# A change to a kernel

A Trainium2 kernel in raw Bass. Each change is traced through the code before it is run; then its result is given, and at the end why.

## The inputs

From the reference program:

~~~python
D_MODEL = 1024
BATCH = 1
SEQ = 512
DEPTH = 2
GRID_W = 64
CTX_LEN = 256
HEAD_DIM = 64
NA_HEADS = 4
NA_WIN_R = 8
NA_WIN_C = 16
ML_HEADS = 4
ML_CONV = 3
ML_CHUNK = 128
MLA_HEADS = 8
MLA_NOPE = 64
MLA_ROPE = 32
MLA_V = 64
Q_LORA = 384
KV_LORA = 256
NA_W = NA_HEADS * HEAD_DIM
ML_W = ML_HEADS * HEAD_DIM
MLA_W = MLA_HEADS * MLA_V
D_MIX = NA_W + ML_W + MLA_W
D_FF = -(-8 * D_MODEL // (3 * 256)) * 256
ROPE_BASE = 10000.0
EPS = 1e-6
Q_BLOCK = 128
NA_SCALE = HEAD_DIM ** -0.5
MLA_SCALE = (MLA_NOPE + MLA_ROPE) ** -0.5
IN_SPLITS = (NA_W, NA_W, NA_W, ML_W, ML_W, ML_W, ML_W, 4 * ML_HEADS, Q_LORA, KV_LORA, MLA_ROPE)
IN_OFFSETS = tuple(sum(IN_SPLITS[:i + 1]) for i in range(len(IN_SPLITS) - 1))
D_IN = sum(IN_SPLITS)
kernel_name = 'hybrid_na_mlstm_mla_dit_block'
_drawn_inputs = setup_inputs
def setup_inputs(seed: int = 0) -> dict:
    key = jax.random.key(seed)
    ks = jax.random.split(key, 24)
    D = D_MODEL
    def nrm(k, shape, s):
        return jax.random.normal(k, shape, jnp.float32) * s
    lin = jnp.linspace(3.0, 6.0, ML_HEADS, dtype=jnp.float32)
    zer = jnp.zeros((ML_HEADS,), jnp.float32)
    gate_base = jnp.concatenate([zer, lin, zer, lin])[None, :]
    return {
        'x': nrm(ks[0], (BATCH, SEQ, D), 1.0),
        'c': nrm(ks[1], (BATCH, D), 1.0),
        'ctx': nrm(ks[2], (BATCH, CTX_LEN, D), 1.0),
        'c_ctx': nrm(ks[3], (D,), 1.0),
        'w_mod': nrm(ks[4], (DEPTH, D, 6 * D), 0.5 * D ** -0.5),
        'b_mod': nrm(ks[5], (DEPTH, 6 * D), 0.02),
        'g_mix': 1.0 + nrm(ks[6], (DEPTH, D), 0.05),
        'g_ffn': 1.0 + nrm(ks[7], (DEPTH, D), 0.05),
        'w_in': nrm(ks[8], (DEPTH, D, D_IN), D ** -0.5),
        'b_gate': gate_base + nrm(ks[9], (DEPTH, 4 * ML_HEADS), 0.1),
        'na_qk_gain': 1.0 + nrm(ks[10], (DEPTH, 2, HEAD_DIM), 0.05),
        'na_rpb': nrm(ks[11], (DEPTH, NA_HEADS, 2 * NA_WIN_R - 1, 2 * NA_WIN_C - 1), 0.2),
        'ml_conv_w': nrm(ks[12], (DEPTH, ML_CONV, 2 * ML_W), ML_CONV ** -0.5),
        'ml_conv_b': nrm(ks[13], (DEPTH, 2 * ML_W), 0.02),
        'ml_head_gain': 1.0 + nrm(ks[14], (DEPTH, ML_HEADS, HEAD_DIM), 0.05),
        'mla_gq': 1.0 + nrm(ks[15], (DEPTH, Q_LORA), 0.05),
        'mla_gkv': 1.0 + nrm(ks[16], (DEPTH, KV_LORA), 0.05),
        'w_uq': nrm(ks[17], (DEPTH, Q_LORA, MLA_HEADS * (MLA_NOPE + MLA_ROPE)), Q_LORA ** -0.5),
        'w_ukv': nrm(ks[18], (DEPTH, KV_LORA, MLA_HEADS * (MLA_NOPE + MLA_V)), KV_LORA ** -0.5),
        'mla_qk_gain': 1.0 + nrm(ks[19], (DEPTH, 2, MLA_NOPE + MLA_ROPE), 0.05),
        'w_out': nrm(ks[20], (DEPTH, D_MIX, D), D_MIX ** -0.5),
        'w_ffn_in': nrm(ks[21], (DEPTH, D, 2 * D_FF), D ** -0.5),
        'w_ffn_out': nrm(ks[22], (DEPTH, D_FF, D), D_FF ** -0.5),
    }
def setup_inputs(seed=0):
    import zlib
    import numpy as np
    out = dict(_drawn_inputs(seed))
    spreads = {}
    factors = {'g_mix': 6.633,
     'na_qk_gain': 8.0,
     'na_rpb': 8.0,
     'ml_conv_b': 36.826,
     'ml_head_gain': 8.0,
     'mla_gq': 8.0,
     'mla_gkv': 8.0,
     'mla_qk_gain': 8.0}
    for name, (base, spread) in spreads.items():
        noise = np.random.default_rng([zlib.crc32(name.encode()), seed]).standard_normal(out[name].shape)
        drawn = base * np.exp(spread * noise) if base else spread * noise
        out[name] = __import__('jax').numpy.asarray(drawn.astype(out[name].dtype))
    for name, factor in factors.items():
        out[name] = (out[name] * factor).astype(out[name].dtype)
    return out
~~~

## The kernel

This version passes the check below. Parts that the changes do not touch are left out, as marked.

~~~python
import concourse.bass as bass
from concourse import mybir
from contextlib import ExitStack
import numpy as np
D_MODEL, SEQ, CTX_LEN, DEPTH = 1024, 512, 256, 2
TOK = CTX_LEN + SEQ
GRID_W, HEAD_DIM = 64, 64
NA_HEADS, NA_WIN_R, NA_WIN_C = 4, 8, 16
ML_HEADS, ML_CHUNK = 4, 128
MLA_HEADS, NOPE, ROPE, V_DIM = 8, 64, 32, 64
QK_DIM = NOPE + ROPE
Q_LORA, KV_LORA = 384, 256
# ... lines 13 to 15 left out
P = 128
KT = D_MODEL // P
TT = TOK // P
CT = CTX_LEN // P
NG = 4 * ML_HEADS
NDR = 2 * NA_WIN_R - 1
NDC = 2 * NA_WIN_C - 1
NEG = -1.0e30
# ... lines 24 to 30 stand in the diff
FF_IN, FF_OUT = [], []
_u = FF0
for _n in FF_GROUPS:
    FF_IN.append(_u)
    FF_OUT.append(_u + 2 * _n)
    _u += 2 * _n + KT
UNITS = _u
RAW = 4
MODU = 12
MODC = 2 * MODU
# ... lines 41 to 47 stand in the diff
C_CONV = 70
C_HG = 86
C_CQ, C_CKV = 88, 91
C_MQ, C_MK = 93, 94
# ... lines 52 to 56 left out
def build(nc, x_t, c_t, w_mod, w_stream, cols, rpb, c_f32, c_rope, c_gate, c_dir, out):
    fp32, fp32r, bf16 = mybir.dt.float32, mybir.dt.float32r, mybir.dt.bfloat16
    ALU, ACT, AX = mybir.AluOpType, mybir.ActivationFunctionType, mybir.AxisListType
    es = ExitStack()
    with es:
        def sb(name, shape, dt=fp32, stack=es):
            return stack.enter_context(nc.sbuf_tensor(name, shape, dt))
        def sem(name):
            return es.enter_context(nc.semaphore(name))
        xres = sb("xres", [P, KT, TOK])
        hhi = sb("hhi", [P, KT, TOK], fp32r)
        hlo = sb("hlo", [P, KT, TOK], fp32r)
# ... lines 69 to 72 left out
        ident = consts[:, 0:P]
        ones = consts[:, P:2 * P]
        ones2 = consts[:, 2 * P:3 * P]
        band = consts[:, 3 * P:3 * P + 256]
# ... lines 77 to 82 stand in the diff
        amix = sb("amix", [P, DEPTH, 2, KT, 2])
        cin = sb("cin", [P, KT, 2])
        csil = sb("csil", [P, KT, 32])
        eps = sb("eps", [P, 1])
        stat = sb("stat", [P, 2, 8])
        psum = es.enter_context(nc.psum_tensor("psum", [P, 8 * 512], fp32))
        def bank(n):
            return psum[:, 512 * n:512 * n + 512]
# ... lines 91 to 126 left out
        def ma_scope(a):
            d = dict(cqhi=a("cqhi", [P, 3, TOK], fp32r), cqlo=a("cqlo", [P, 3, TOK], fp32r),
                     ckhi=a("ckhi", [P, 2, TOK], fp32r), cklo=a("cklo", [P, 2, TOK], fp32r),
                     kr=a("krraw", [P, TOK]), sqk=a("masqk", [P, TOK]), sqq=a("masqq", [P, TOK]),
# ... lines 131 to 137 stand in the diff
                     rec=a("marec", [P, TOK]), of=a("maof", [P, TOK]))
            return d
        def ff_scope(a):
            return dict(uhi=a("uhi", [P, 8, TOK], fp32r), ulo=a("ulo", [P, 8, TOK], fp32r),
                        sa=a("ffsa", [P, 2, TOK]), uf=a("ffuf", [P, 2, TOK]))
        RNG, NRM, NA, ML, MA, FF = (scope(f) for f in (ring_scope, norm_scope, na_scope, ml_scope, ma_scope, ff_scope))
        mrow = RNG["row"]
        dirm = mrow[:, 0:2 * P]
        xin = [sem(f"xin{k}") for k in range(KT)]
# ... lines 147 to 152 left out
        w_used = sem("w_used")
# ... lines 154 to 165 left out
        out_done = sem("out_done")
        sq2, rs2 = sem("head_squares"), sem("head_rsqrt")
        bias_ps, bias_ev, o_ps = sem("bias_ps"), sem("bias_ev"), sem("o_ps")
        ml_t, ml_a, ml_d = sem("ml_tensor"), sem("ml_scalar"), sem("ml_vector")
        ma_t, ma_a, ma_d = sem("ma_tensor"), sem("ma_scalar"), sem("ma_vector")
        bank_full = [sem(f"bank_full{i}") for i in range(4)]
        bank_free = [sem(f"bank_free{i}") for i in range(4)]
        k_proj, q_proj, k_sq, q_sq = sem("k_projected"), sem("q_projected"), sem("k_squares"), sem("q_squares")
        k_r, q_r, k_t, q_t = sem("k_rsqrt"), sem("q_rsqrt"), sem("k_scaled"), sem("q_scaled")
# ... lines 175 to 180 stand in the diff
            for g, n in enumerate(FF_GROUPS):
                if j < at + n:
                    return FF_IN[g] - FF0 + 2 * (j - at)
# ... lines 184 to 188 left out
        def u0(l, off):
            return l * UNITS + off
# ... lines 191 to 194 left out
        def ranges(full):
            return [(CTX_LEN, TOK), (0, CTX_LEN)] if full else [(CTX_LEN, TOK)]
# ... lines 197 to 241 left out
        def lat_x(l, h, i):
            return TT * (MLA_HEADS * l + h) + i + 1
        def lat_back(l, h, i, n):
            at = lat_steps(l) * h + i - n
            return (at // lat_steps(l), at % lat_steps(l)) if at >= 0 else None
        def ring_order():
            order = []
            for l in range(DEPTH):
                full, n = l < DEPTH - 1, lat_steps(l)
                for h in range(-2, MLA_HEADS + 1):
                    now, nxt, nxt2 = 0 <= h < MLA_HEADS, 0 <= h + 1 < MLA_HEADS, 0 <= h + 2 < MLA_HEADS
# ... lines 253 to 282 stand in the diff
        Q_PS = psum[:, 512 * 3:512 * 3 + TOK]
        AV_BANK = 7
        XQ, CQ = slice(0, SEQ), slice(SEQ, TOK)
        def o_rows(h):
            return slice(64 * (h % 2), 64 * (h % 2) + 64), slice(64 - 64 * (h % 2), 128 - 64 * (h % 2))
# ... lines 288 to 290 left out
        def v_pairs(x):
            return x[:, 2:8, :].rearrange("p k t -> p (k t)").rearrange("p (j t n) -> p j t n", j=MLA_HEADS // 2, t=TT)
# ... lines 293 to 365 left out
        def _(act):
            A = nc.scalar.activation
            chain, hi_next, nph, smalls = [0], [0], [0], [0]
            def seq(ins):
                chain[0] += 1
                ins.then_inc(act_chain, 1)
                act.wait_ge(act_chain, chain[0])
# ... lines 373 to 378 left out
            def his(upto):
                while hi_next[0] < min(upto, DEPTH * UNITS):
                    hi(hi_next[0], hi_next[0], first=hi_next[0] < 2)
                    hi_next[0] += 1
            def barrier(next_unit):
                his(next_unit + 2)
                nph[0] += 1
                act.drain().then_inc(act_phase, 1)
                act.wait_ge(pe_phase, nph[0])
                act.wait_ge(dve_phase, nph[0])
# ... lines 389 to 571 left out
            def latent_act(l, full):
                n, scale = lat_steps(l), QK_DIM ** -0.5
                G = lambda h: MLA_HEADS * l + h
                qw = TOK if full else SEQ
                rk, rq = MA["r"][:, 0, :], MA["r"][:, 1, :]
                def filled(*name):
                    at = RINGS[(l,) + name]
                    act.wait_ge(bank_full[at % 4], at // 4 + 1)
                    return bank(RING_BANKS[at % 4]), at % 4
                def probs(h, i):
# ... lines 582 to 586 left out
                    back = lat_back(l, h, i, 3)
# ... lines 588 to 593 left out
                    A(MA["phi"][:, s % 3, :], src, ACT.Exp, scale=scale).then_inc(bank_free[b], 1)
                def v_hi(t):
                    src, b = filled("v", t)
                    v = src.rearrange("p (j a n) -> p j a n", j=MLA_HEADS // 2, a=2)
                    A(v_heads(hhi, t, 0), v[:, :, 0, :], ACT.Copy)
                    A(v_heads(hhi, t, 1), v[:, :, 1, :], ACT.Copy).then_inc(ma_v, 1)
                def k_square(h):
# ... lines 601 to 607 stand in the diff
                        act.wait_ge(k_lo, G(h))
                    for x, (c0, c1) in enumerate(((CTX_LEN, TOK), (0, CTX_LEN))):
                        src, b = filled("sumk", h, x)
                        A(rk[:, c0:c1], src[:, 0:c1 - c0], ACT.Ln, bias=eps[:, 0:1], scale=1.0 / QK_DIM).then_inc(bank_free[b], 1)
                    act.wait_ge(bank_free[b], RINGS[l, "sumk", h, 1] // 4 + 1)
                    A(rk, rk, ACT.Exp, scale=-0.5).then_inc(k_r, 1)
                def q_rsqrt(h):
                    if G(h):
                        act.wait_ge(q_lo, G(h))
                    for x, cs in enumerate((XQ, CQ) if full else (XQ,)):
                        src, b = filled("sumq", h, x)
                        A(rq[:, cs], src[:, 0:cs.stop - cs.start], ACT.Ln, bias=eps[:, 0:1],
                          scale=1.0 / QK_DIM).then_inc(bank_free[b], 1)
                    act.wait_ge(bank_free[b], RINGS[l, "sumq", h, 1 if full else 0] // 4 + 1)
                    A(rq[:, 0:qw], rq[:, 0:qw], ACT.Exp, scale=-0.5).then_inc(q_r, 1)
                def k_round(h):
                    act.wait_ge(k_t, G(h) + 1)
                    A(MA["khi"][0:96, h % 2, :], rk[0:96, :], ACT.Copy).then_inc(k_hi, 1)
                def q_round(h):
                    act.wait_ge(q_t, G(h) + 1)
                    A(MA["qhi"][0:96, h % 2, 0:qw], rq[0:96, 0:qw], ACT.Copy).then_inc(q_hi, 1)
# ... lines 629 to 688 stand in the diff
                                row(h + 1, 1)
            def ff_act(l, full):
                q0 = 0 if full else CTX_LEN
# ... lines 692 to 711 left out
            for l in range(DEPTH):
# ... lines 713 to 715 left out
                barrier(u0(l, NA_QK))
                for pr in range(2):
                    na_pair(l, pr, full)
                    barrier(u0(l, NA_QK) + 2 * pr + 2)
                    att_act(NA, l, "na", (2 * pr, 2 * pr + 1), 1.0)
                    barrier(u0(l, NA_QK) + 2 * pr + 2)
                his(u0(l, ML_G))
                barrier(u0(l, ML_G))
                ml_act(l, full)
# ... lines 725 to 731 stand in the diff
                his(u0(l, FF0) + 2)
                ff_act(l, full)
                barrier(u0(l + 1, 0))
        @block.tensor
        def _(pe):
            mm = nc.tensor.matmul
            nph, nfill = [0], [0]
            def barrier():
                nph[0] += 1
                pe.drain().then_inc(pe_phase, 1)
                pe.wait_ge(act_phase, nph[0])
                pe.wait_ge(dve_phase, nph[0])
            def mm3(dst, ah, al, bh, bl, first, last):
                mm(dst, ah, bh, start=first, stop=False)
                mm(dst, ah, bl, start=False, stop=False)
                return mm(dst, al, bh, start=False, stop=last)
            def unit(u):
                pe.wait_ge(lo_done, u + 1)
                return whi[:, u % 2, :], wlo[:, u % 2, :]
            def feature_unit(u, pair, rr, srch=None, srcl=None, m=P, nk=KT, at=0, done=True, tiles=None, last=None):
                srch, srcl = (hhi, hlo) if srch is None else (srch, srcl)
                wh, wl = whi[:, u % 2, :], wlo[:, u % 2, :]
# ... lines 754 to 875 left out
                def inverse(h, s, b, blk, qt, nk):
                    pe.wait_ge(s_rs, s + 1)
                    if b >= 2:
                        pe.wait_ge(o_lo, b - 1)
                    mm(bank(6 + b % 2)[:, 256 + P * qt:256 + P * qt + P], ones, S["dg"][:, s % 2, :],
                       start=True, stop=True).then_inc(inv_ps, 1)
# ... lines 882 to 1048 left out
            def latent_pe(l, full):
                n = lat_steps(l)
                G = lambda h: MLA_HEADS * l + h
# ... lines 1052 to 1058 left out
                def scores(h, i):
# ... lines 1060 to 1070 left out
                    else:
                        at = RINGS[l, "row", h, 1]
                        pe.wait_ge(bank_free[at % 4], at // 4 + 1)
                        for k in range(CT):
                            ks = slice(P * k, P * k + P)
                            ins = mm3(dst[:, CTX_LEN * k:CTX_LEN * k + CTX_LEN], kh[:, ks], kl[:, ks],
                                      qh[:, CQ], ql[:, CQ], True, True)
                    ins.then_inc(bank_full[b], 1)
                def values(h, i):
# ... lines 1080 to 1087 stand in the diff
                        dst, b = fill("avc", h)
                        for k in range(CT):
                            cs = slice(CTX_LEN * k, CTX_LEN * k + CTX_LEN)
                            ins = mm3(dst[:, 0:CTX_LEN], v_ones(hhi, h, k), v_ones(hlo, h, k), MA["phi"][:, s % 3, cs],
                                      MA["plo"][:, s % 3, cs], k == 0, k == CT - 1)
                        ins.then_inc(bank_full[b], 1)
                def v_tile(t):
                    wh, wl = unit(u0(l, MA_V))
                    dst, b = fill("v", t)
                    for k in range(2):
                        ts, c = slice(P * t, P * t + P), slice(512 * k, 512 * k + 512)
                        mm(dst, MA["ckhi"][:, k, ts], wh[:, c], start=k == 0, stop=False)
# ... lines 1100 to 1119 stand in the diff
                        cs = XQ if r0 else CQ
                        if r0 == 0:
                            pe.wait_ge(k_sq, G(h) + 1)
                        for k in range(3):
# ... lines 1124 to 1132 stand in the diff
                        dst, b = fill("sumk", h, x)
                        mm(dst[:, 0:r1 - r0], ones[0:96, :], MA["sqk"][0:96, r0:r1], start=True, stop=True).then_inc(bank_full[b], 1)
                def q_sums(h):
                    pe.wait_ge(q_sq, G(h) + 1)
                    for x, cs in enumerate((XQ, CQ) if full else (XQ,)):
                        dst, b = fill("sumq", h, x)
                        mm(dst[:, 0:cs.stop - cs.start], ones[0:96, :], MA["sqq"][0:96, cs], start=True, stop=True)\
                            .then_inc(bank_full[b], 1)
                def max_scores(h, t):
                    dst, b = fill("max", h, t)
                    mm(dst, MA["qhi"][0:96, h % 2, P * t:P * t + P], MA["khi"][0:96, h % 2, CTX_LEN:TOK],
                       start=True, stop=True).then_inc(bank_full[b], 1)
                def max_context(h, pair):
                    if pair == 0:
                        pe.wait_ge(k_hi, G(h) + 1)
                        pe.wait_ge(q_hi, G(h) + 1)
                    dst, b = fill("ctx", h, pair)
                    for x in range(2):
                        t = 2 * pair + x
                        ins = mm(dst[:, CTX_LEN * x:CTX_LEN * x + CTX_LEN], MA["qhi"][0:96, h % 2, P * t:P * t + P],
                                 MA["khi"][0:96, h % 2, 0:CTX_LEN], start=True, stop=True)
# ... lines 1154 to 1196 stand in the diff
            def ff_in_unit(u, par, ab, full, tiles=None):
                wh, wl = unit(u)
                dst = ff_psum(par, ab, full)
# ... lines 1200 to 1268 left out
        def _(dve):
            V = nc.vector
            chain, nph, taken = [0], [0], [0]
            def seq(ins):
                chain[0] += 1
                ins.then_inc(dve_chain, 1)
                dve.wait_ge(dve_chain, chain[0])
            def barrier():
                nph[0] += 1
                dve.drain().then_inc(dve_phase, 1)
                dve.wait_ge(pe_phase, nph[0])
                dve.wait_ge(act_phase, nph[0])
# ... lines 1281 to 1602 left out
            def latent_dve(l, full):
                n = lat_steps(l)
                G = lambda h: MLA_HEADS * l + h
                qw = TOK if full else SEQ
                rk, rq, mx = MA["r"][:, 0, :], MA["r"][:, 1, :], MA["mx"]
                def filled(*name):
                    at = RINGS[(l,) + name]
                    dve.wait_ge(bank_full[at % 4], at // 4 + 1)
                    return bank(RING_BANKS[at % 4]), at % 4
                def probs_lo(h, i):
                    s = lat_step(l, h, i)
                    at = RINGS[l, "st", h, i]
                    dve.wait_ge(bank_free[at % 4], at // 4 + 1)
                    V.tensor_tensor(MA["plo"][:, s % 3, :], MA["p"][:, s % 2, :], MA["phi"][:, s % 3, :],
                                    ALU.subtract).then_inc(p_lo, 1)
                def v_lo(t):
                    at = RINGS[l, "v", t]
                    dve.wait_ge(ma_v, TT * l + t + 1)
                    v = bank(RING_BANKS[at % 4]).rearrange("p (j a n) -> p j a n", j=MLA_HEADS // 2, a=2)
# ... lines 1622 to 1627 stand in the diff
                def q_scale(h):
                    dve.wait_ge(q_r, G(h) + 1)
                    seq(V.scalar_tensor_tensor(rq[:, 0:qw], Q_PS[:, 0:qw], lc[:, l, C_MQ:C_MQ + 1], rq[:, 0:qw], ALU.mult, ALU.mult))
                    rotate(rq[:, XQ]).then_inc(q_t, 1)
                def k_rest(h):
                    dve.wait_ge(k_hi, G(h) + 1)
                    V.tensor_tensor(MA["klo"][0:96, h % 2, :], rk[0:96, :], MA["khi"][0:96, h % 2, :], ALU.subtract).then_inc(k_lo, 1)
                def q_rest(h):
# ... lines 1636 to 1714 stand in the diff
                for g, n in enumerate(FF_GROUPS):
                    b, bo = u0(l, FF_IN[g]), u0(l, FF_OUT[g])
                    gj, gx = l * HG + j0, l * XPL + (3 + g) * KT
                    for j in range(j0, j0 + n):
                        uf, hi_, lo_ = FF["uf"][:, j % 2, q0:], FF["uhi"][:, j - j0, q0:], FF["ulo"][:, j - j0, q0:]
                        dve.wait_ge(ff_sa, l * HG + j + 1)
                        V.tensor_tensor(uf, FF["sa"][:, j % 2, q0:], ff_psum(j % 2, 1, full), ALU.mult).then_inc(ff_uf, 1)
# ... lines 1722 to 1736 left out
                    mod_mix(1, 1)
            V.memset(csil[:, :, :], 0.0).then_inc(csil_zero, 1)
            V.memset(eps[:, :], EPS).then_inc(ff_free, 2)
# ... lines 1740 to 1745 stand in the diff
            for l in range(DEPTH):
                full = l < DEPTH - 1
                norm_phase(l, 0, True)
                seq(V.drain())
                na_inputs(l)
                barrier()
                for pr in range(2):
                    na_pair(l, pr, full)
                    barrier()
# ... lines 1755 to 1770 left out
def weight_units(w_in, w_uq, w_ukv, w_out, w_ffn_in, w_ffn_out):
# ... lines 1772 to 1779 left out
    for l in range(DEPTH):
        def put(u, *parts):
            flat = np.concatenate([x.reshape(P, -1) for x in parts], axis=1)
            s[l, u, :, :flat.shape[1]] = flat
# ... lines 1784 to 1795 left out
        for at, n in ((0, 0), (64, 1), (32, 2), (96, 3)):
# ... lines 1797 to 1807 left out
        put(MA_KR, r)
        uq = rows(w_uq[l]).reshape(P, Q_LORA // P, MLA_HEADS, QK_DIM)
        uq = np.concatenate([uq, uq[..., NOPE + h2:], uq[..., NOPE:NOPE + h2]], axis=-1)
# ... lines 1811 to 1817 stand in the diff
            put(ML_OUT + j, wo[:, 2:4, 4 * j:4 * j + 4].transpose(0, 2, 1, 3))
        for j in range(4):
            put(MA_OUT + j, wo[:, 4:8, 2 * j:2 * j + 2].transpose(0, 2, 1, 3))
# ... lines 1821 to 1916 left out
def kernel(**inputs):
# ... lines 1918 to 1921 left out
    aps = [nc.dram_tensor(k, v.shape, mybir.dt.from_np(v.dtype), kind="ExternalInput").ap() for k, v in arrays.items()]
    aps.append(nc.dram_tensor("out", (P, KT, SEQ), mybir.dt.float32, kind="ExternalOutput").ap())
# ... lines 1924 to 1927 left out
~~~

## The check

Each version is built for the chip and then run in the instruction-level simulator with its race detector on. The run must end, and the outputs must be finite and agree with the reference within bounds. A version can fail by a data race, a semaphore race, a deadlock, NaN or inf, wrong values, a read of memory that it has not written, or a refusal by the build. The simulator fills memory that was never written with NaN and refuses most reads of bytes that still belong to an earlier tile.

## Change 1, to the kernel above

~~~diff
--- before.py
+++ after.py
@@ -24,7 +24,8 @@
 UW = 1024
 NA_V, NA_QK, NA_OUT = 0, 2, 6
 ML_G, ML_QK, ML_O, ML_V, ML_OUT = 8, 9, 13, 15, 17
-MA_CQ, MA_KR, MA_CKV, MA_V, MA_HEAD, MA_OUT = 19, 22, 23, 25, 26, 30
+MA_CQ, MA_KR, MA_CKV, MA_V, MA_OUT = 19, 22, 23, 26, 30
+MA_HEAD = (25, 27, 28, 29)
 FF0 = 34
 FF_GROUPS = (8, 8, 6)
 assert sum(FF_GROUPS) * P == D_FF
@@ -41,7 +42,7 @@
 MOD_HEAD = 8
 MOD_GATE = 12
 RING = 3
-RING_AT = 21344
+RING_AT = 21216
 C_GMIX, C_GFFN, C_BMOD = 0, 8, 16
 C_NAQ, C_NAK = 64, 66
 C_GI, C_GF, C_GM = 67, 68, 69
@@ -77,6 +78,7 @@
         colmask = consts[:, 3 * P + 256:3 * P + 320]
         msel = consts[:, 3 * P + 320:3 * P + 322]
         identb = sb("identb", [P, P], bf16)
+        identr = sb("identr", [P, P], fp32r)
         dirmask = sb("dirmask", [P, 2, P], bf16)
         lc = sb("lc", [P, DEPTH, NCOL])
         mods = sb("mods", [P, DEPTH, 48, 2])
@@ -131,7 +133,7 @@
                      r=a("mar", [P, 2, TOK]), tab=a("marope", [P, SEQ]), rt=a("mart", [P, SEQ]),
                      qhi=a("maqhi", [P, 2, TOK], fp32r), qlo=a("maqlo", [P, 2, TOK], fp32r),
                      khi=a("makhi", [P, 2, TOK], fp32r), klo=a("maklo", [P, 2, TOK], fp32r),
-                     mx=a("mamax", [P, 16]))
+                     mx=a("mamax", [P, 8]), mn=a("maneg", [P, 8], fp32r))
             with ExitStack() as s:
                 d.update(t=sb("mat", [P, TOK], fp32, s))
             d.update(p=a("map", [P, 2, 512]), phi=a("maphi", [P, 3, 512], fp32r), plo=a("maplo", [P, 3, 512], fp32r),
@@ -175,6 +177,7 @@
         k_hi, q_hi, k_lo, q_lo = sem("k_hi"), sem("q_hi"), sem("k_lo"), sem("q_lo")
         p_lo, av_x, col_max = sem("p_lo"), sem("values_x"), sem("col_max")
         o_rec, o_mul, o_hi, ma_v = sem("o_inverse"), sem("o_scaled"), sem("o_hi"), sem("v_hi")
+        oc_rec, oc_hi = sem("o_inverse_context"), sem("o_hi_context")
         HG = D_FF // P
         def FFU(j):
             at = 0
@@ -253,30 +256,29 @@
                     for i in range(n):
                         if now:
                             order.append((l, "st", h, i))
-                        if h == -2 and i < TT:
-                            order.append((l, "v", i))
-                        if nxt and i == 0:
-                            order += [(l, "sumq", h + 1, x) for x in range(2 if full else 1)]
-                        if nxt and i in (2, 3):
-                            order.append((l, "ctx", h + 1, i - 2))
-                        if nxt and i == 3:
-                            order.append((l, "max", h + 1, 0))
-                        if nxt and i == 4:
-                            order += [(l, "max", h + 1, 1), (l, "max", h + 1, 2)]
-                        if nxt and i == 5:
-                            order.append((l, "max", h + 1, 3))
-                            if full:
-                                order.append((l, "ctx", h + 1, 2))
-                        if nxt2 and i == 4:
-                            order += [(l, "sumk", h + 2, x) for x in range(2)]
+                        if i == 4 and nxt:
+                            order += [(l, "max", h + 1, 0), (l, "max", h + 1, 1)]
+                        if i == 5 and nxt:
+                            order += [(l, "max", h + 1, 2), (l, "max", h + 1, 3)]
+                        if i == 6 and nxt:
+                            order.append((l, "ctx", h + 1, 2))
                         back = lat_back(l, h, i, 2)
                         if back is not None and back[0] < MLA_HEADS and back[1] == TT:
                             order.append((l, "avc", back[0]))
-                        if nxt and i == n - 1:
+                        if i == 3 and nxt:
+                            order += [(l, "ctx", h + 1, 0), (l, "ctx", h + 1, 1)]
+                        if i == 4 and nxt2:
+                            order += [(l, "sumk", h + 2, x) for x in range(2)]
+                        if i == n - 1 and nxt2:
+                            order += [(l, "sumq", h + 2, x) for x in range(2 if full else 1)]
+                        if h == -1 and i < TT:
+                            order.append((l, "v", i))
+                        if i == n - 1 and nxt:
                             order += [(l, "row", h + 1, x) for x in range(2 if full else 1)]
             return {name: at for at, name in enumerate(order)}
-        def o_count(l, h, x):
-            return (2 * h if l < DEPTH - 1 else MLA_HEADS * (DEPTH - 1) * 2 + h) + x
+        def c_done(l, h):
+            at = RINGS[l, "avc", h]
+            return bank_free[at % 4], at // 4 + 1
         RINGS = ring_order()
         RING_BANKS = (0, 1, 2, 6)
         K_PS = psum[:, 512 * 4 + 256:512 * 6]
@@ -601,7 +603,10 @@
                     act.wait_ge(k_proj, G(h) + 1)
                     A(MA["sqk"][0:64, :], K_PS[0:64, :], ACT.Square).then_inc(k_sq, 1)
                 def q_square(h):
-                    act.wait_ge(q_proj, G(h) + 1)
+                    if h % 2:
+                        act.wait_ge(w_used, u0(l, MA_HEAD[h // 2]) + 1)
+                    else:
+                        act.wait_ge(q_proj, G(h) // 2 + 1)
                     A(MA["sqq"][0:96, 0:qw], Q_PS[0:96, 0:qw], ACT.Square).then_inc(q_sq, 1)
                 def k_rsqrt(h):
                     if G(h):
@@ -629,60 +634,59 @@
                 def row(h, x):
                     src, b = filled("row", h, x)
                     cs = (XQ, CQ)[x]
-                    A(MA["qhi"][96:97, h % 2, cs], src[96:97, 0:cs.stop - cs.start], ACT.Copy, scale=-1.0).then_inc(bank_free[b], 1)
-                def inverse(h, x):
+                    A(MA["qhi"][96:97, h % 2, cs], src[0:1, 0:cs.stop - cs.start], ACT.Copy, scale=-1.0).then_inc(bank_free[b], 1)
+                def inverse(h):
                     ro, rs = o_rows(h)
-                    cs = (XQ, CQ)[x]
-                    if x == 0:
-                        act.wait_ge(av_x, lat_x(l, h, TT - 1))
-                        src = bank(AV_BANK)
-                    else:
-                        src, b = filled("avc", h)
-                    m = o_count(l, h, x)
-                    if m:
-                        act.wait_ge(o_mul, m)
-                    seq(A(MA["rec"][ro, cs], src[rs, 0:cs.stop - cs.start], ACT.Ln))
-                    A(MA["rec"][ro, cs], MA["rec"][ro, cs], ACT.Exp, scale=-1.0).then_inc(o_rec, 1)
-                def o_round(h, x):
+                    act.wait_ge(av_x, lat_x(l, h, TT - 1))
+                    if G(h):
+                        act.wait_ge(o_mul, G(h))
+                    seq(A(MA["rec"][ro, XQ], bank(AV_BANK)[rs, :], ACT.Ln))
+                    A(MA["rec"][ro, XQ], MA["rec"][ro, XQ], ACT.Exp, scale=-1.0).then_inc(o_rec, 1)
+                def inverse_context(h):
                     ro, rs = o_rows(h)
-                    cs, ts = (XQ, CQ)[x], (slice(CTX_LEN, TOK), slice(0, CTX_LEN))[x]
-                    act.wait_ge(o_mul, o_count(l, h, x) + 1)
-                    A(hhi[ro, h // 2, ts], MA["of"][ro, cs], ACT.Copy).then_inc(o_hi, 1)
+                    src, b = filled("avc", h)
+                    if h:
+                        act.wait_ge(*c_done(l, h - 1))
+                    seq(A(MA["rec"][ro, CQ], src[rs, 0:CTX_LEN], ACT.Ln))
+                    A(MA["rec"][ro, CQ], MA["rec"][ro, CQ], ACT.Exp, scale=-1.0).then_inc(oc_rec, 1)
+                def o_round(h):
+                    ro, rs = o_rows(h)
+                    act.wait_ge(o_mul, G(h) + 1)
+                    A(hhi[ro, h // 2, CTX_LEN:TOK], MA["of"][ro, XQ], ACT.Copy).then_inc(o_hi, 1)
+                def o_round_context(h):
+                    ro, rs = o_rows(h)
+                    act.wait_ge(*c_done(l, h))
+                    A(hhi[ro, h // 2, 0:CTX_LEN], MA["of"][ro, CQ], ACT.Copy).then_inc(oc_hi, 1)
                 for h in range(-2, MLA_HEADS + 1):
                     now, nxt, nxt2, was = (0 <= x < MLA_HEADS for x in (h, h + 1, h + 2, h - 1))
-                    if nxt2 and h % 2 == 0 and h >= 0:
-                        his(u0(l, MA_HEAD) + (h + 2) // 2 + 2)
-                    if h == MLA_HEADS - 2:
-                        his(u0(l, MA_OUT) + 2)
                     for i in range(n):
                         if now:
                             probs(h, i)
-                        if h == -2 and i < TT:
+                        if i == 0 and nxt:
+                            k_round(h + 1)
+                        if i == 0 and h in (1, 3, 6):
+                            his(u0(l, {1: MA_HEAD[2], 3: MA_HEAD[3], 6: MA_OUT + 1}[h]) + 1)
+                        if i == (1 if full else 2) and was:
+                            inverse(h - 1)
+                        if i == 2 and nxt:
+                            q_round(h + 1)
+                        if i == 2 and was and full:
+                            inverse_context(h - 1)
+                        if i == 3 and nxt2:
+                            k_square(h + 2)
+                        if i == 3 and was:
+                            o_round(h - 1)
+                        if i == 4 and was and full:
+                            o_round_context(h - 1)
+                        if i == 5 and nxt2:
+                            q_square(h + 2)
+                            k_rsqrt(h + 2)
+                        if h == -1 and i < TT:
                             v_hi(i)
-                            if i == TT - 1:
-                                his(u0(l, MA_HEAD) + 2)
-                        if i == 0 and nxt:
-                            q_rsqrt(h + 1)
-                            k_round(h + 1)
-                        if i == 2:
-                            if nxt:
-                                q_round(h + 1)
-                            if was:
-                                inverse(h - 1, 0)
-                                if full:
-                                    inverse(h - 1, 1)
-                        if i == 3:
-                            if nxt2:
-                                k_square(h + 2)
-                            if was:
-                                o_round(h - 1, 0)
-                        if i == 4:
-                            if nxt2:
-                                q_square(h + 2)
-                            if was and full:
-                                o_round(h - 1, 1)
-                        if i == 5 and nxt2:
-                            k_rsqrt(h + 2)
+                        if h == -1 and i == n - 1:
+                            his(u0(l, MA_HEAD[1]) + 1)
+                        if i == n - 1 and nxt2:
+                            q_rsqrt(h + 2)
                         if i == n - 1 and nxt:
                             row(h + 1, 0)
                             if full:
@@ -725,7 +729,7 @@
                 his(u0(l, MA_CQ))
                 barrier(u0(l, MA_CQ))
                 ma_act(l, full)
-                barrier(u0(l, MA_V))
+                barrier(u0(l, MA_HEAD[0]))
                 latent_act(l, full)
                 barrier(u0(l, MA_OUT))
                 norm_phase(l, 1, full)
@@ -1080,8 +1084,8 @@
                     s = lat_step(l, h, i)
                     pe.wait_ge(p_lo, s + 1)
                     if i < TT:
-                        if i == 0 and o_count(l, h, 0):
-                            pe.wait_ge(o_mul, o_count(l, h, 0) - (1 if full and h else 0))
+                        if i == 0 and G(h):
+                            pe.wait_ge(o_mul, G(h))
                         mm3(bank(AV_BANK), v_ones(hhi, h, i), v_ones(hlo, h, i), MA["phi"][:, s % 3, :],
                             MA["plo"][:, s % 3, :], i == 0, i == TT - 1).then_inc(av_x, 1)
                     else:
@@ -1100,20 +1104,18 @@
                         mm(dst, MA["cklo"][:, k, ts], wh[:, c], start=False, stop=False)
                         ins = mm(dst, MA["ckhi"][:, k, ts], wl[:, c], start=False, stop=k == 1)
                     ins.then_inc(bank_full[b], 1)
-                def k_project(h):
-                    wh, wl = unit(u0(l, MA_HEAD) + h // 2)
+                def k_project(h, r0, r1):
+                    wh, wl = unit(u0(l, MA_HEAD[h // 2]))
                     if G(h):
-                        pe.wait_ge(k_t, G(h))
-                    for r0, r1 in ranges(True):
-                        if r0 == 0 and G(h):
-                            pe.wait_ge(q_t, G(h))
-                        for k in range(2):
-                            c = 512 * (h % 2) + 384 + 64 * k
-                            ins = mm3(K_PS[0:64, r0:r1], wh[:, c:c + 64], wl[:, c:c + 64],
-                                      MA["ckhi"][:, k, r0:r1], MA["cklo"][:, k, r0:r1], k == 0, k == 1)
-                    ins.then_inc(k_proj, 1)
+                        pe.wait_ge(q_t if r0 == 0 else k_t, G(h))
+                    for k in range(2):
+                        c = 512 * (h % 2) + 384 + 64 * k
+                        ins = mm3(K_PS[0:64, r0:r1], wh[:, c:c + 64], wl[:, c:c + 64],
+                                  MA["ckhi"][:, k, r0:r1], MA["cklo"][:, k, r0:r1], k == 0, k == 1)
+                    if r0 == 0:
+                        ins.then_inc(k_proj, 1)
                 def q_project(h):
-                    wh, wl = unit(u0(l, MA_HEAD) + h // 2)
+                    wh, wl = unit(u0(l, MA_HEAD[h // 2]))
                     if G(h):
                         pe.wait_ge(q_t, G(h))
                     for r0, r1 in ranges(full):
@@ -1124,9 +1126,7 @@
                             c = 512 * (h % 2) + P * k
                             ins = mm3(Q_PS[:, cs], wh[:, c:c + P], wl[:, c:c + P],
                                       MA["cqhi"][:, k, r0:r1], MA["cqlo"][:, k, r0:r1], k == 0, k == 2)
-                    ins.then_inc(q_proj, 1)
-                    if h % 2:
-                        pe.drain().then_inc(w_used, 1)
+                    ins.then_inc(w_used if h % 2 else q_proj, 1)
                 def k_sums(h):
                     pe.wait_ge(k_sq, G(h) + 1)
                     for x, (r0, r1) in enumerate(ranges(True)):
@@ -1154,43 +1154,49 @@
                     ins.then_inc(bank_full[b], 1)
                 def max_row(h, x):
                     dst, b = fill("row", h, x)
-                    pe.wait_ge(col_max, (2 * G(h) if full else MLA_HEADS * (DEPTH - 1) + G(h)) + x + 1)
+                    if x == 0:
+                        pe.wait_ge(col_max, G(h) + 1)
+                    else:
+                        at = RINGS[l, "ctx", h, 2]
+                        pe.wait_ge(bank_free[at % 4], at // 4 + 1)
                     for t in range(2 if x else 4):
-                        c = 12 + t if x else 8 + t
-                        ins = mm(dst[96:97, P * t:P * t + P], MA["mx"][:, c:c + 1], ident, start=True, stop=True)
+                        c = 4 + t if x else t
+                        ins = mm(dst[0:1, P * t:P * t + P], MA["mn"][:, c:c + 1], identr[:, :], start=True, stop=True)
                     ins.then_inc(bank_full[b], 1)
                 for h in range(-2, MLA_HEADS + 1):
                     now, nxt, nxt2 = (0 <= x < MLA_HEADS for x in (h, h + 1, h + 2))
                     for i in range(n):
                         if now:
                             scores(h, i)
-                        if h == -2 and i < TT:
+                        if i == 2 and nxt2:
+                            k_project(h + 2, CTX_LEN, TOK)
+                        if i == 3 and nxt2:
+                            k_project(h + 2, 0, CTX_LEN)
+                        if i == 4 and nxt:
+                            max_scores(h + 1, 0)
+                            max_scores(h + 1, 1)
+                        if i == 4 and nxt2:
+                            q_project(h + 2)
+                        if i == 5 and nxt:
+                            max_scores(h + 1, 2)
+                            max_scores(h + 1, 3)
+                        if i == 6 and nxt:
+                            max_context(h + 1, 2)
+                        back = lat_back(l, h, i, 2)
+                        if back is not None and back[0] < MLA_HEADS:
+                            values(*back)
+                        if i == 3 and nxt:
+                            max_context(h + 1, 0)
+                            max_context(h + 1, 1)
+                        if i == 4 and nxt2:
+                            k_sums(h + 2)
+                        if i == n - 1 and nxt2:
+                            q_sums(h + 2)
+                        if h == -1 and i < TT:
                             v_tile(i)
                             if i == TT - 1:
                                 pe.drain().then_inc(w_used, 1)
-                        if nxt and i == 0:
-                            q_sums(h + 1)
-                        if nxt2 and i == 2:
-                            k_project(h + 2)
-                        if nxt and i in (2, 3):
-                            max_context(h + 1, i - 2)
-                        if nxt and i == 3:
-                            max_scores(h + 1, 0)
-                        if nxt2 and i == 3:
-                            q_project(h + 2)
-                        if nxt and i == 4:
-                            max_scores(h + 1, 1)
-                            max_scores(h + 1, 2)
-                        if nxt and i == 5:
-                            max_scores(h + 1, 3)
-                            if full:
-                                max_context(h + 1, 2)
-                        if nxt2 and i == 4:
-                            k_sums(h + 2)
-                        back = lat_back(l, h, i, 2)
-                        if back is not None and back[0] < MLA_HEADS:
-                            values(*back)
-                        if nxt and i == n - 1:
+                        if i == n - 1 and nxt:
                             max_row(h + 1, 0)
                             if full:
                                 max_row(h + 1, 1)
@@ -1622,6 +1628,7 @@
                     V.tensor_tensor(v_heads(hlo, t, 0), v[:, :, 0, :], v_heads(hhi, t, 0), ALU.subtract)
                     V.tensor_tensor(v_heads(hlo, t, 1), v[:, :, 1, :], v_heads(hhi, t, 1), ALU.subtract).then_inc(bank_free[at % 4], 1)
                 def k_scale(h):
+                    dve.wait_ge(q_sq, G(h) + 1)
                     dve.wait_ge(k_r, G(h) + 1)
                     V.scalar_tensor_tensor(rk[0:64, :], K_PS[0:64, :], lc[0:64, l, C_MK:C_MK + 1], rk[0:64, :], ALU.mult, ALU.mult)
                     V.tensor_tensor(rk[64:96, :], MA["kr"][64:96, :], rk[64:96, :], ALU.mult).then_inc(k_t, 1)
@@ -1636,79 +1643,80 @@
                     dve.wait_ge(q_hi, G(h) + 1)
                     V.tensor_tensor(MA["qlo"][0:96, h % 2, 0:qw], rq[0:96, 0:qw], MA["qhi"][0:96, h % 2, 0:qw],
                                     ALU.subtract).then_inc(q_lo, 1)
+                def v_ones_set():
+                    one = ones[:, 0:64].unsqueeze(1).broadcast_to([P, TT, 64])
+                    for j in range(MLA_HEADS // 2):
+                        V.tensor_scalar(v_pairs(hhi)[:, j, :, 64:128], one, 1.0, None, ALU.mult)
+                        V.tensor_scalar(v_pairs(hlo)[:, j, :, 64:128], one, 0.0, None, ALU.mult)
                 def max_x(h, t):
                     src, b = filled("max", h, t)
                     V.tensor_reduce(mx[:, t:t + 1], src, AX.X, ALU.max).then_inc(bank_free[b], 1)
                 def max_c(h, pair):
                     src, b = filled("ctx", h, pair)
-                    c = (4, 6, 12)[pair]
-                    ins = V.tensor_reduce(mx[:, c:c + 2], src.rearrange("p (t k) -> p t k", t=2), AX.X, ALU.max)
-                    ins.then_inc(bank_free[b], 1)
+                    dst = MA["mn"][:, 4:6] if pair == 2 else mx[:, 4 + 2 * pair:6 + 2 * pair]
+                    V.tensor_reduce(dst, src.rearrange("p (t k) -> p t k", t=2), AX.X, ALU.max).then_inc(bank_free[b], 1)
                 def max_both(h):
                     at = RINGS[l, "max", h, 3]
                     dve.wait_ge(bank_free[at % 4], at // 4 + 1)
-                    V.tensor_tensor(mx[:, 8:12], mx[:, 0:4], mx[:, 4:8], ALU.max).then_inc(col_max, 1)
-                def o_scale(h, x):
+                    V.tensor_tensor(MA["mn"][:, 0:4], mx[:, 0:4], mx[:, 4:8], ALU.max).then_inc(col_max, 1)
+                def o_scale(h):
                     ro, rs = o_rows(h)
-                    cs = (XQ, CQ)[x]
-                    m = o_count(l, h, x)
-                    dve.wait_ge(o_rec, m + 1)
-                    if x == 0:
-                        if m:
-                            dve.wait_ge(o_hi, m)
-                        V.tensor_tensor(MA["of"][ro, cs], bank(AV_BANK)[ro, :], MA["rec"][ro, cs], ALU.mult).then_inc(o_mul, 1)
-                    else:
-                        at = RINGS[l, "avc", h]
-                        seq(V.tensor_tensor(MA["of"][ro, cs], bank(RING_BANKS[at % 4])[ro, 0:CTX_LEN], MA["rec"][ro, cs], ALU.mult))
-                        V.drain().then_inc(bank_free[at % 4], 1)
-                        V.drain().then_inc(o_mul, 1)
-                def o_rest(h, x):
+                    dve.wait_ge(o_rec, G(h) + 1)
+                    if G(h):
+                        dve.wait_ge(o_hi, G(h))
+                    V.tensor_tensor(MA["of"][ro, XQ], bank(AV_BANK)[ro, :], MA["rec"][ro, XQ], ALU.mult).then_inc(o_mul, 1)
+                def o_scale_context(h):
                     ro, rs = o_rows(h)
-                    cs, ts = (XQ, CQ)[x], (slice(CTX_LEN, TOK), slice(0, CTX_LEN))[x]
-                    dve.wait_ge(o_hi, o_count(l, h, x) + 1)
-                    V.tensor_tensor(hlo[ro, h // 2, ts], MA["of"][ro, cs], hhi[ro, h // 2, ts], ALU.subtract)
-                one = ones[:, 0:64].unsqueeze(1).broadcast_to([P, TT, 64])
-                for j in range(MLA_HEADS // 2):
-                    V.tensor_scalar(v_pairs(hhi)[:, j, :, 64:128], one, 1.0, None, ALU.mult)
-                    V.tensor_scalar(v_pairs(hlo)[:, j, :, 64:128], one, 0.0, None, ALU.mult)
+                    at = RINGS[l, "avc", h]
+                    dve.wait_ge(oc_rec, h + 1)
+                    if h:
+                        dve.wait_ge(oc_hi, h)
+                    V.tensor_tensor(MA["of"][ro, CQ], bank(RING_BANKS[at % 4])[ro, 0:CTX_LEN], MA["rec"][ro, CQ],
+                                    ALU.mult).then_inc(bank_free[at % 4], 1)
+                def o_rest(h):
+                    ro, rs = o_rows(h)
+                    dve.wait_ge(o_hi, G(h) + 1)
+                    V.tensor_tensor(hlo[ro, h // 2, CTX_LEN:TOK], MA["of"][ro, XQ], hhi[ro, h // 2, CTX_LEN:TOK], ALU.subtract)
+                def o_rest_context(h):
+                    ro, rs = o_rows(h)
+                    dve.wait_ge(oc_hi, h + 1)
+                    V.tensor_tensor(hlo[ro, h // 2, 0:CTX_LEN], MA["of"][ro, CQ], hhi[ro, h // 2, 0:CTX_LEN], ALU.subtract)
                 for h in range(-2, MLA_HEADS + 1):
                     now, nxt, was = (0 <= x < MLA_HEADS for x in (h, h + 1, h - 1))
                     for i in range(n):
-                        if h == -2 and i < TT:
-                            v_lo(i)
                         if i == 0 and nxt:
                             k_scale(h + 1)
                         if i == 1 and nxt:
                             q_scale(h + 1)
-                        if i == 2:
-                            if was:
-                                o_scale(h - 1, 0)
-                                if full:
-                                    o_scale(h - 1, 1)
-                            if nxt:
-                                k_rest(h + 1)
-                                q_rest(h + 1)
-                        if i == 3:
-                            if nxt:
-                                max_c(h + 1, 0)
-                                max_c(h + 1, 1)
-                            if was:
-                                o_rest(h - 1, 0)
-                        if i == 4:
-                            if nxt:
-                                max_x(h + 1, 0)
-                                max_x(h + 1, 1)
-                            if was and full:
-                                o_rest(h - 1, 1)
+                        if i == 2 and was:
+                            o_scale(h - 1)
+                        if i == 2 and nxt:
+                            k_rest(h + 1)
+                            q_rest(h + 1)
+                        if i == 3 and was and full:
+                            o_scale_context(h - 1)
+                        if i == 3 and nxt:
+                            max_c(h + 1, 0)
+                            max_c(h + 1, 1)
+                        if i == 4 and nxt:
+                            max_x(h + 1, 0)
+                            max_x(h + 1, 1)
                         if i == 5 and nxt:
                             max_x(h + 1, 2)
                             max_x(h + 1, 3)
                             max_both(h + 1)
-                            if full:
-                                max_c(h + 1, 2)
-                                V.drain().then_inc(col_max, 1)
+                        if i == 6 and nxt:
+                            max_c(h + 1, 2)
+                        if i == 4 and was:
+                            o_rest(h - 1)
+                        if i == 5 and was and full:
+                            o_rest_context(h - 1)
                         if now:
                             probs_lo(h, i)
+                        if h == -1 and i < TT:
+                            if i == 0:
+                                v_ones_set()
+                            v_lo(i)
             def ff_dve(l, full):
                 q0 = 0 if full else CTX_LEN
                 j0 = 0
@@ -1740,6 +1748,7 @@
             V.memset(stat[:, :, :], 0.0).then_inc(x_free, 2)
             dve.wait_ge(const_in, 48)
             V.tensor_copy(identb[:, :], ident)
+            V.tensor_copy(identr[:, :], ident)
             V.tensor_copy(dirmask[:, :, :], dirm.rearrange("p (d s) -> p d s", d=2))
             seq(V.tensor_scalar(lc[:, :, C_NAQ:C_NAQ + 2], lc[:, :, C_NAQ:C_NAQ + 2],
                                 HEAD_DIM ** -0.5, None, ALU.mult))
@@ -1811,7 +1820,7 @@
         ukv = rows(w_ukv[l]).reshape(P, KV_LORA // P, MLA_HEADS, NOPE + V_DIM)
         put(MA_V, ukv[..., NOPE:])
         for j in range(MLA_HEADS // 2):
-            put(MA_HEAD + j, uq[:, :, 2 * j], ukv[:, :, 2 * j, :NOPE], uq[:, :, 2 * j + 1], ukv[:, :, 2 * j + 1, :NOPE])
+            put(MA_HEAD[j], uq[:, :, 2 * j], ukv[:, :, 2 * j, :NOPE], uq[:, :, 2 * j + 1], ukv[:, :, 2 * j + 1, :NOPE])
         wo = rows(w_out[l]).reshape(P, KT, KT, P)
         for j in range(2):
             put(NA_OUT + j, wo[:, 0:2, 4 * j:4 * j + 4].transpose(0, 2, 1, 3))
~~~

### Trace

1. Hunks in diff order.
- Units: `MA_V` moves to 26, `MA_HEAD` becomes (25, 27, 28, 29), and the host packing follows it.
- `RING_AT` drops by 128; `identr` is a new [P,P] fp32r tensor; `mx` shrinks to 8 columns and `mn` [P,8] fp32r is added.
- `oc_rec`, `oc_hi` and `c_done` are added; `o_count` goes; `ring_order` is reordered.
- ACT: `q_square` waits on `w_used` for odd heads, `row` reads partition 0, `inverse` and `o_round` split by context, and the schedule and `his` calls move.
- PE: `values` wait, split `k_project` (banks 4, 5), `q_project` increment, fp32r `max_row`, new schedule.
- DVE: `k_scale` waits on `q_sq`, maxima go to `mn`, output scaling splits, ones are set at h=-1, `identr` is copied.

2. Space. `identr` costs 128*4 = 512 bytes. `mx` plus `mn` stay 64 bytes. MA words: cq 4608, ck 3072, kr/sqk/sqq 2304, r 1536, tab/rt 1024, q/k hi/lo 6144, mx/mn 16, p/phi/plo 4096 (over the popped `t`), rec/of 1536, total 24336, or 97344 bytes. The fixed tensors have left-out lines, so the full total cannot be formed. The ring start falls by exactly 128 words, matching `identr` for the ring end. No failure follows from printed lines.

3. Weight slots. Slot is u%2. `barrier(u0(l, MA_HEAD[0]))` runs `his` to 27, so units 25 and 26 are rounded by then. Unit 25 serves heads 0 and 1, last read by `q_project(1)` at h=-1, i=4, whose last matmul makes `w_used` 26 (for l=0). Unit 26 is read by `v_tile` at i=0..5, and the drain at i=5 makes 27. The increments stay in unit order. Unit 27 is rounded at h=-1, i=n-1 for head 2 at h=0; unit 28 at h=1 for head 4 at h=2; unit 29 at h=3 for head 6 at h=4; units 30 and 31 at h=6, after `q_project(7)` at h=5. Each replaced slot has finished by then.

4. Does the undrained `w_used` increment signal too early? It hangs on the last matmul of `q_project`; the Trainium skill says matmuls complete in program order and engine-attached updates fire on completion. The odd head's K matmuls at i=2 and 3 come earlier. Closed.

5. `q_square` counts. Even heads increment `q_proj`: G=0,2,8 need 1,2,5, equal to G//2+1. Odd h=1 needs `w_used` 26, h=3 needs 28, h=7 needs 30, each made by its own `q_project`. Closed.

6. Shared bank 4. Q context is its first half, K context its second; K latent columns are bank 5. `k_project(h+2, CTX_LEN, TOK)` waits `k_t` for bank 5; the context part waits `q_t`, after DVE has read both K and Q of the previous head. `k_square` waits `k_proj`. `q_project` waits `k_sq` before its context part. Could ACT read Q in bank 4 while DVE reads K? `dve.wait_ge(q_sq, G(h) + 1)` closes that, and `q_scale` follows on the same queue behind `q_r`.

7. Ring order. For full n=7, a middle head fills st0, st1, avc, st2, st3, ctx0, ctx1, st4, max0, max1, sumk0, sumk1, st5, max2, max3, st6, ctx2, sumq0, sumq1, row0, row1. The PE loop produces exactly this, `values` lying between ctx2 and the later entries. For n=6 the avc, st6, ctx2 and second sumq/row entries vanish on both sides.

8. Deadlock on ring reuse (each fill needs the one four back). ctx1 needs avc freed: PE fills avc at i=1, ACT `inverse_context` runs at i=2, DVE frees it at i=3 before `max_c`. sumk0 needs ctx1, freed by that `max_c`. max3 needs sumk0: ACT frees it in `k_rsqrt` at i=5, after st5 and `q_project` at i=4, both already issued. st6 needs sumk1, same function. sumq0 needs max2, row0 needs st6, row1 needs ctx2. Next st0 needs sumq0, freed at i=6. `values(h,0)` at i=2 waits `o_mul`; ACT `inverse` at i=1 and DVE `o_scale` at i=2 need only `values(h-1,5)` from i=0. No cycle.

9. First trips. h=-2 fills sumk 0,1 and sumq 2,3. h=-1 fills v0..v2 at 4..6, ctx 7,8, v3 9, max 10,11, sumk 12,13, v4 14, max 15,16, v5 17, ctx2 18, sumq 19,20, row 21,22. Fill 10 needs v2: DVE frees it after `k_rest`/`q_rest`, which need ACT rounds at i=0 and 2. Fill 16 needs 12: ACT reaches `k_rsqrt(1)` after v4, which is filled as 14. Fill 17 needs 13, same call. For n=6, v5 follows sumq and needs v4, while ACT reads v5 before sumq; PE needs sumk1 for sumq, already freed. Closed.

10. Last trip. At h=8, i=0 and 1 give `values(7,5)` and `values(7,6)`; `inverse(7)`, scaling and rounding follow. For l=1, i=1 gives `values(7,5)` and `inverse` is at i=2. No output is skipped.

11. Context output. `rec` CQ waits `c_done(l, h - 1)`, so DVE has read the old value. ACT reads avc, increments `oc_rec`, then DVE reads it; no same-bank overlap. `of` CQ waits `oc_hi` h. `o_round_context` waits `c_done(l, h)`. Context runs only in l=0, so counts h and h+1 fit. Latent `rec` and `of` use `o_mul` and `o_hi` with G, one increment a head.

12. V storage. `v_ones_set` writes columns 64:128 at h=-1, after the phase barrier; `v_hi` and `v_lo` write the others. PE reads through `p_lo`, which DVE increments later. Outputs of heads 4..7 land in hhi tiles 2 and 3, which hold V of heads 0..3 at most, already consumed.

13. Maxima. `mn` 0:4 comes from `max_both` before `col_max` G+1; `mn` 4:6 from `max_c` pair 2 before its `bank_free`, for which `max_row(h,1)` waits. Rewriting at the next head follows later PE fills, hence after the old row matmuls. Columns 6:8 are never read. Does fp32r rounding hurt? The row was already rounded on entry to `qhi`, and one shift is common to numerator and denominator.

14. Legality. Both `max_row` operands are fp32r. Its output moves to `dst[0:1]`; the Trainium skill's PSUM page says fp32r matmuls force the full column group, so partition 0 is the fitting place. ACT reads 0:1 and writes 96:97, both quadrant starts. The DVE max reduction writes fp32r, not an additive accumulation. The Trainium skill does not say whether one fp32r stationary column is refused. `identr` is written after `const_in` in the prologue, barriers before its first use.

15. Rounding buffers. `k_rsqrt(h+2)` waits `k_lo`, `q_rsqrt(h+2)` waits `q_lo`, both from DVE i=2. `sqk` and `sqq` are rewritten only after ACT has waited for the previous head's sums. `k_round(h+1)` follows `probs(h,0)`, so scores of h-1 are complete.

16. Nothing fails on printed lines. The riskiest new access is DVE's K read beside ACT's Q read in bank 4, closed by the `q_sq` wait. Remaining doubt is the one-column fp32r matmul and the unseen space total. The forecast is a pass.

Verdict before the run: it passes the check (chance of passing: 82 in 100).

### Result

The version passed the check. It also gave the right result on a Trainium2 chip.

## Why change 1 passed

A near version failed with a data race:

~~~text
PsumBankConflict: PSUM bank conflict (core 0): DVE READ(psum) and the earlier Activation READ(psum) both use PSUM bank 4, partitions 0-31, and nothing orders them: the earlier instruction is Activation instruction #259 and engine DVE is only synchronized with Activation instructions through #258.
Prior Instruction I-1314 : ACT Activation wait:S[q_projected]>=1 out=[dt.float32@masqq_set:[[768, 96], [1, 768]]] in=[dt.float32@psum_set+1536:[[4096, 96], [1, 768]], 0, 1, 0] func=ActivationFunctionType.Square  update:S[q_squares]++1
[cut]
~~~

From that version to this one:

~~~diff
--- before.py
+++ after.py
@@ -664,5 +664,4 @@
                             probs(h, i)
                         if i == 0 and nxt:
-                            q_rsqrt(h + 1)
                             k_round(h + 1)
                         if i == 0 and h in (1, 3, 6):
@@ -681,10 +680,12 @@
                             o_round_context(h - 1)
                         if i == 5 and nxt2:
+                            q_square(h + 2)
                             k_rsqrt(h + 2)
-                            q_square(h + 2)
                         if h == -1 and i < TT:
                             v_hi(i)
                         if h == -1 and i == n - 1:
                             his(u0(l, MA_HEAD[1]) + 1)
+                        if i == n - 1 and nxt2:
+                            q_rsqrt(h + 2)
                         if i == n - 1 and nxt:
                             row(h + 1, 0)
@@ -1628,4 +1629,5 @@
                     V.tensor_tensor(v_heads(hlo, t, 1), v[:, :, 1, :], v_heads(hhi, t, 1), ALU.subtract).then_inc(bank_free[at % 4], 1)
                 def k_scale(h):
+                    dve.wait_ge(q_sq, G(h) + 1)
                     dve.wait_ge(k_r, G(h) + 1)
                     V.scalar_tensor_tensor(rk[0:64, :], K_PS[0:64, :], lc[0:64, l, C_MK:C_MK + 1], rk[0:64, :], ALU.mult, ALU.mult)
~~~

The place most likely to break is PSUM bank 4. `Q_PS` puts Q's context columns in its first half, and `K_PS` starts at `512 * 4 + 256`, its second half. `q_square` reads Q on ScalarE while `k_scale` reads K on VectorE, both from partition 0 up. The columns are disjoint, but the skill's PSUM page says two engines on one bank and quadrant collide, read against read included.

In the near version `k_rsqrt(h + 2)` came before `q_square(h + 2)`, and `k_scale` waited only for `k_r`. The message fits: the prior instruction is the Square over 96 partitions and 768 columns that increments `q_squares`. It is Activation #259, and DVE is synchronized only through #258, likely the Exp that increments `k_r`. The DVE reader is not named in the printed text, but `k_scale`'s read of `K_PS[0:64, :]` fits: of the printed VectorE reads in this phase only it and `q_scale` touch bank 4, and `q_scale` waits for `q_r`, which follows the Square.

This version adds `dve.wait_ge(q_sq, G(h) + 1)`, so the K read starts after the Square has completed. It also puts `q_square` ahead of `k_rsqrt`, so `k_r` now comes after the Square. The same diff moves `q_rsqrt` from `i == 0` to the end of the previous head; it reads only ring banks 0, 1, 2 and 6, so it plays no part in the bank 4 conflict. Whether either of the two bank 4 edits alone suffices is not run. In the kernel before the change, `q_square` at `i == 4` preceded `k_rsqrt` at `i == 5`, which protected the same pair through `k_r`.

The trace in hindsight. Step 6 decided it: it asked about ACT reading Q while DVE reads K in bank 4, and closed it with the `q_sq` wait; step 16 ranked it riskiest. Recounted: 24336 words are 97344 bytes, the 21 ring entries of a middle full head, fills 0 to 22 of the first trips, and the `w_used` targets 26, 28 and 30. The full space total in step 2 and the barriers behind `identr` in step 14 rested on left-out lines. The pass settles that the space fits and that the build accepts the one-column fp32r matmul; the correct chip result supports that matmul on hardware too.

To carry over. When a change reorders ScalarE reads and the semaphore increments VectorE waits on, list every PSUM bank the two engines share by quadrant, reads and disjoint columns included, and check that the awaited increment comes after the other engine's last access.
